# A change to a kernel

A Trainium2 kernel in Tile. Each change is traced through the code before it is run; then its result is given, and at the end why.

## The inputs

From the reference program:

~~~python
D_MODEL = 1024
BATCH = 1
SEQ = 256
DEPTH = 2
GRID_W = 64
CTX_LEN = 256
N_MIXERS = 3
D_FF = 2816
N_MOD = 9
EPS = 1e-6
SSD_D_INNER = 2 * D_MODEL
SSD_HEAD_DIM = 64
SSD_N_HEADS = SSD_D_INNER // SSD_HEAD_DIM
SSD_N_GROUPS = 4
SSD_D_STATE = 128
SSD_CONV_W = 5
SSD_CHUNK = 128
SSD_GN = SSD_N_GROUPS * SSD_D_STATE
SSD_CONV_DIM = SSD_D_INNER + 2 * SSD_GN
SSD_IN_DIM = SSD_D_INNER + SSD_CONV_DIM + 2 * SSD_N_HEADS
POOL_WINDOWS = (2, 4, 8, 16)
POOL_GROUPS = 4
POOL_GROUP_DIM = D_MODEL // POOL_GROUPS
HY_ORDER = 2
HY_SHORT_W = 3
HY_EMB_DIM = 33
HY_BANDS = (HY_EMB_DIM - 1) // 2
HY_FILTER_HIDDEN = 64
HY_MAX_DECAY = math.log(1e-2) / 0.3
HY_MIN_DECAY = math.log(1e-2) / 1.5
kernel_name = "hybrid_ssd_pool_hyena_prefix_dit"
~~~

The reference program's inputs, by name, type and shape:

~~~text
x: float32 [1, 256, 1024]
c: float32 [1, 1024]
ctx: float32 [1, 256, 1024]
c_ctx: float32 [1024]
ada_w: float32 [2, 1024, 9216]
ada_b: float32 [2, 9216]
norm_g: float32 [2, 3, 1024]
ffn_w_gate: float32 [2, 2, 1024, 2816]
ffn_w_up: float32 [2, 2, 1024, 2816]
ffn_w_down: float32 [2, 2, 2816, 1024]
ssd_w_in: float32 [1, 1024, 5184]
ssd_conv_w: float32 [1, 5, 3072]
ssd_conv_b: float32 [1, 3072]
ssd_a_log: float32 [1, 2, 32]
ssd_dt_bias: float32 [1, 2, 32]
ssd_d: float32 [1, 32]
ssd_norm_g: float32 [1, 2048]
ssd_w_out: float32 [1, 2048, 1024]
pool_w: float32 [1, 4, 256, 256]
pool_b: float32 [1, 4, 256]
pool_scale: float32 [1, 1024]
hy_w_in: float32 [0, 1024, 3072]
hy_conv_w: float32 [0, 3, 3072]
hy_conv_b: float32 [0, 3072]
hy_filt_w1: float32 [0, 33, 64]
hy_filt_b1: float32 [0, 64]
hy_filt_w2: float32 [0, 64, 64]
hy_filt_b2: float32 [0, 64]
hy_filt_w3: float32 [0, 64, 4096]
hy_filt_freq: float32 [0, 2, 64]
hy_bias: float32 [0, 2, 1024]
hy_w_out: float32 [0, 1024, 1024]
final_g: float32 [1024]
~~~

## The kernel

This version passes the check below. Parts that the changes do not touch are left out, as marked.

~~~python
from collections import deque
from contextlib import ExitStack
from itertools import chain
import concourse.bass as bass
import concourse.tile as tile
from concourse import mybir
from concourse._compat import with_exitstack
F32 = mybir.dt.float32
F32R = mybir.dt.float32r
BF16 = mybir.dt.bfloat16
AF = mybir.ActivationFunctionType
ALU = mybir.AluOpType
P = 128
D = 1024
KD = D // P
F = 2816
NF = F // P
S = 256
NG = 4
HG = 8
HD = 64
EPS = 1e-6
C_NG = 0
C_FG = C_NG + 48
C_AB = C_FG + 8
C_CW = C_AB + 144
C_CB = C_CW + 120
C_PB = C_CB + 24
C_PS = C_PB + 8
C_DTB = C_PS + 8
C_ALOG = C_DTB + 1
C_DSK = C_ALOG + 64
C_CT = C_DSK + 32
C_END = C_CT + 16
LAT = slice(S, 2 * S)
PSUM_BANKS = {"a": 4, "b": 2, "c0": 1, "c1": 1}
WAVE = (
# ... lines 38 to 40 left out
CELLS = "00 10 01 11 20 02 12 21 22 30 31 32 03 13 23 33 40 41 42 43 50 51 52 04 14 05 15 24 06 07 16 17 25 26 27 34 35 36 37 44 45 46 47 53 54 55 56 57"
POOL_O = (1, 3)
POOL_Z = (1, 3)
POOL_A = ()
ZBUFS = 2
NC0 = 2
PLAN = "ZEAZEEAAEAAEAEEEEEDABBABAZBAEBEBEEEAAEEEDAAZAOABEOBAEEEBOEEEBAEZZBAEDEAAOABABOAOBOBBEEEEAEEEZAEDBABOZABOBOBBOBBOOOOO"
# ... lines 48 to 67 left out
):
    nc = tc.nc
    v, sc, pe, gp = nc.vector, nc.scalar, nc.tensor, nc.gpsimd
    const = ctx.enter_context(tc.tile_pool(name="const", bufs=1))
    xres = ctx.enter_context(tc.tile_pool(name="xres", bufs=1))
    wp = ctx.enter_context(tc.tile_pool(name="wp", bufs=4))
    tp = ctx.enter_context(tc.tile_pool(name="tp", bufs=2))
    small = ctx.enter_context(tc.tile_pool(name="small", bufs=4))
    stu = ctx.enter_context(ExitStack())
    upool = [stu.enter_context(tc.tile_pool(name="u0", bufs=1))]
    ps = ctx.enter_context(tc.tile_pool(name="ps", bufs=8, space=bass.MemoryType.PSUM))
    dram = ctx.enter_context(tc.tile_pool(name="dram", bufs=1, space=bass.MemoryType.DRAM))
    turn = [0]
    def bank(nm, tag):
        if tag == "c":
            turn[0] ^= 1
            tag = f"c{turn[0]}"
        return ps.tile([P, 512], F32, tag=f"ps{tag}", name=nm, bufs=PSUM_BANKS[tag])
    def tmp(nm, tag, n=512):
        return tp.tile([P, 512], F32, tag=f"t{tag}", name=nm)[:, 0:n]
    def f32(ap):
        return ap.bitcast(F32)
    def skip(pool, nbytes):
        pool.tile([P, nbytes // 4], F32, name="skip", tag="skip", bufs=1)
    pk = const.tile([P, C_END], F32, name="pk")
    cb2 = [const.tile([P, D], F32, name=f"cb{i}") for i in range(2)]
    XH = [xres.tile([P, 2 * S], F32, name=f"x{d}") for d in range(KD)]
    X = [t[:, LAT] for t in XH]
    cs = const.tile([P, 4 * P], F32, name="cs")
    ident, tri = cs[:, 0:P], [cs[:, P : 2 * P], cs[:, 2 * P : 3 * P]]
    ones = cs[:, 3 * P : 4 * P]
    gp.memset(ones, 1.0)
    epsc = const.tile([P, 1], F32, name="epsc")
    v.memset(epsc, EPS)
    mhalf = const.tile([P, 4], F32, name="mhalf")
    v.memset(mhalf, -0.5)
    def col(c0, i=0):
        return pk[:, c0 + i : c0 + i + 1]
    M = [const.tile([P, 72, 2], F32, name=f"m{l}") for l in range(2)]
    def ada_tile(l, part, d, who):
        t = part * KD + d
        w = adap[-1].tile([P, D], F32, tag="adaw", name="adaw")
        nc.sync.dma_start(w, ada[l, t])
        for i in who:
            junk = tp.tile([P, D], BF16, tag="td", name="junk")
            v.scalar_tensor_tensor(
                junk, w, 1.0, cb2[i], op0=ALU.mult, op1=ALU.mult, accum_out=M[l][:, t, i : i + 1]
            )
    jobs, adap, pace = deque(), [], [0.0, 0.0]
    def ada_later(l, parts, who):
        for part in parts:
            for d in range(KD):
                jobs.append((l, part, d, who))
    def ada_some():
        pace[1] += pace[0]
        while pace[1] >= 1 and jobs:
            pace[1] -= 1
            ada_tile(*jobs.popleft())
    def ada_need(l, part):
        while any(j[:2] == (l, part) for j in jobs):
            ada_tile(*jobs.popleft())
    def mcol(l, i, part, nm):
        ada_need(l, part)
        o = const.tile([P, KD], F32, name=nm)
        a = part * KD
        b0 = C_AB + 72 * l + a
        v.tensor_tensor(o, M[l][:, a : a + KD, i], pk[:, b0 : b0 + KD], op=ALU.add)
        return o
    def scale_cols(l, i, sub, nm):
        s = mcol(l, i, 3 * sub + 1, nm + "s")
        o = const.tile([P, KD], F32, name=nm + "a")
        g0 = C_NG + (3 * l + sub) * KD
        v.scalar_tensor_tensor(o, s, 1.0, pk[:, g0 : g0 + KD], op0=ALU.add, op1=ALU.mult)
        return o
    def gate_cols(l, i, sub, factor, nm):
        m = mcol(l, i, 3 * sub + 2, nm + "m")
        if factor == 1.0:
            return m
        o = const.tile([P, KD], F32, name=nm + "g")
        v.tensor_scalar(o, m, factor, None, op0=ALU.mult)
        return o
    rings = [wp] * 4
    def wload(src, n=D):
        pool = rings.pop(0)
        rings.append(pool)
        r = pool.tile([P, D], F32, tag="raw", name="raw")
        nc.sync.dma_start(r[:, 0:n], src)
        return pool, r
    def whigh(pool, r, n=D):
        hi = pool.tile([P, D], F32R, tag="hi", name="hi")
        sc.activation(hi[:, 0:n], r[:, 0:n], AF.Copy)
        return hi
    def wlow(pool, r, hi, n=D, sub=None):
        lo = pool.tile([P, D], F32R, tag="lo", name="lo")
        (sub or v).tensor_tensor(lo[:, 0:n], r[:, 0:n], f32(hi[:, 0:n]), op=ALU.subtract)
        return hi, lo
    def wsplit(src, n=D, sub=None):
        pool, r = wload(src, n)
        return wlow(pool, r, whigh(pool, r, n), n, sub)
    def mm3(out, wh, wl, xh, xl, start, stop):
        pe.matmul(out, wh, xh, start=start, stop=False)
        pe.matmul(out, wl, xh, start=False, stop=False)
        pe.matmul(out, wh, xl, start=False, stop=stop)
    def prod(o, w, k, u, tok):
        c = slice(k * P, (k + 1) * P)
        mm3(o, w[0][:, c], w[1][:, c], u[0][k][:, tok], u[1][k][:, tok], k == 0, k == KD - 1)
    class Norm:
        def __init__(self, T):
            self.T, self.acc, self.n = T, None, 0
        def add(self, x):
            self.n += 1
            if self.n == 1:
                self.acc = tp.tile([P, 512], F32, tag="nacc", name="nacc", bufs=1)[:, 0 : self.T]
                sc.activation(self.acc, x, AF.Square)
                return
            q = tmp("nsq", "cd"[self.n % 2], self.T)
            sc.activation(q, x, AF.Square)
            if self.n < KD:
                v.tensor_tensor(self.acc, self.acc, q, op=ALU.add)
            else:
                self.last = q
        def rms(self, beside=lambda i: None):
            n = self.T // P
            p1 = bank("nst", "c")
            for i, q in enumerate((self.acc, self.last)):
# ... lines 193 to 196 left out
                if i == 0:
                    part = small.tile([P, 4], F32, tag="mp", name="mp")[:, 0:n]
                    sc.activation(part, p1[:, 0:n], AF.Identity, scale=1.0 / D, bias=epsc)
            ms = small.tile([P, 4], F32, tag="ms", name="ms")[:, 0:n]
            v.scalar_tensor_tensor(ms, p1[:, 4 : 4 + n], 1.0 / D, part, op0=ALU.mult, op1=ALU.add)
            r = small.tile([P, 4], F32, tag="rs", name="rs")[:, 0:n]
            gp.tensor_tensor(r, ms, mhalf[:, 0:n], op=ALU.pow)
            return r
        def finish(self, beside=lambda i: None):
            n = self.T // P
            r = self.rms(beside)
            beside(2)
            p2 = bank("nbc", "c")
            for j in range(n):
                pe.transpose(p2[:, j * P : (j + 1) * P], r[:, j : j + 1].to_broadcast([P, P]), ident)
            beside(3)
            return p2[:, 0 : self.T]
    def modulate(d, x, rstd, ab, u):
        n = x.shape[-1]
        t = tmp("mt", "a", n)
        v.tensor_tensor(t, x, rstd, op=ALU.mult)
        w = tmp("mu", "b", n)
        for tok, a, b in ab:
            sc.activation(u[0][d][:, tok], t[:, tok], AF.Identity, scale=a, bias=b)
            gp.tensor_scalar(w[:, tok], t[:, tok], a, b, op0=ALU.mult, op1=ALU.add)
        v.tensor_tensor(u[1][d], w, f32(u[0][d]), op=ALU.subtract)
    def utiles(T):
        uh = [upool[0].tile([P, T], F32R, name=f"uh{d}", tag=f"uh{d}") for d in range(KD)]
        ul = [upool[0].tile([P, T], F32R, name=f"ul{d}", tag=f"ul{d}") for d in range(KD)]
        return uh, ul
    ALL = slice(0, 2 * S)
    ONE = slice(0, S)
    def swiglu(l, s, T, product, gated, blocks, hid, nh, done, early):
# ... lines 230 to 232 left out
        def gateup(f):
# ... lines 234 to 241 left out
            a = hid.tile([P, T], F32R, tag="hh", name="hh", bufs=nh)
            sc.activation(a, h, AF.Copy)
            b = hid.tile([P, T], F32R, tag="hl", name="hl", bufs=nh)
# ... lines 245 to 265 left out
    def gate(pg, pu):
        n = pg.shape[-1]
        sg = tmp("sg", "a", n)
        sc.activation(sg, pg, AF.Silu)
        h = tmp("hf", "b", n)
        v.tensor_tensor(h, sg, pu, op=ALU.mult)
        return h
    def axpy(x, p, g):
        v.scalar_tensor_tensor(x, p, g, x, op0=ALU.mult, op1=ALU.add)
    def c1(t, d):
        return t[:, d : d + 1]
    TV, TS, NV = S + 2, 320, 3
    class Scaled:
        def __init__(self, l, sub, hs=None, ls=None):
            self.a = scale_cols(l, 0, sub, f"a{l}{sub}")
            self.b = mcol(l, 0, 3 * sub, f"b{l}{sub}")
            if hs:
                self.h, self.l = hs, ls
                return
            c = slice(0, TV)
            h = vp.tile([P, KD, TS], F32R, tag="vh", name="vh")[:, :, c]
            l = vp.tile([P, KD, TS], F32R, tag="vl", name="vl")[:, :, c]
            self.shift(h[:, :, S:], l[:, :, S:], self.b.unsqueeze(2).to_broadcast([P, KD, 2]))
            self.h, self.l = [h[:, d, :] for d in range(KD)], [l[:, d, :] for d in range(KD)]
        def shift(self, h, l, b):
            sc.activation(h, b, AF.Copy)
            v.tensor_tensor(l, b, f32(h), op=ALU.subtract)
        def add(self, d):
            h, l = self.h[d][:, 0:S], self.l[d][:, 0:S]
            sc.activation(h, X[d], AF.Copy, scale=c1(self.a, d))
            v.scalar_tensor_tensor(l, X[d], c1(self.a, d), f32(h), op0=ALU.mult, op1=ALU.subtract)
        def cell(self, o, w, k):
            c = slice(k * P, (k + 1) * P)
            mm3(o, w[0][:, c], w[1][:, c], self.h[k], self.l[k], k == 0, k == KD - 1)
    skip(upool[0], 128)
    u = utiles(2 * S)
    with ExitStack() as st:
        wp0 = st.enter_context(tc.tile_pool(name="wp0", bufs=2))
        rings.extend([wp0] * 2)
        st2 = ExitStack()
        an0 = st2.enter_context(tc.tile_pool(name="an0", bufs=10))
        adap.append(an0)
        tc.keep_in_program_order(sc.preload_act_table_set("silu_and_others"))
        nc.sync.dma_start(pk, pack)
        nc.sync.dma_start(ident, idn)
        cT = an0.tile([P, KD, 32], F32, name="cT", bufs=1)
        gp.memset(cT, 0.0)
        sc.activation(cT[:, :, 0:2], pk[:, C_CT : C_CT + 16].rearrange("p (k i) -> p k i", i=2), AF.Silu)
        sb1 = an0.tile([P, KD], F32, name="sb1", bufs=1)
        v.tensor_scalar(sb1, pk[:, C_AB + KD : C_AB + 2 * KD], 1.0, None, op0=ALU.add)
        sel = an0.tile([P, 2], F32, name="sel", bufs=1)
        v.tensor_copy(sel, ident[:, 0:2])
        for i in range(1, 4):
            v.tensor_tensor(sel, sel, ident[:, 32 * i : 32 * i + 2], op=ALU.add)
        a00 = an0.tile([P, KD, 2], F32, name="a00", bufs=1)
        b00 = an0.tile([P, KD, 2], F32, name="b00", bufs=1)
        rs, toks, bcs = [], [], []
        ads, prs, xcs, mts, raws, his, ws, outs = [], [], [], [], [], [], [], {}
        def w_X(j):
            lo, hi = XH[2 * j], XH[2 * j + 1]
            nc.sync.dma_start(lo, hx[j * P : (j + 1) * P, 0:512])
            nc.sync.dma_start(hi, hx[j * P : (j + 1) * P, 512:D])
            toks.append((lo, hi, small.tile([P, 2], F32, tag="ss2", name="ss2")))
        def w_v(j):
            lo, hi, ss = toks[j]
            v.scalar_tensor_tensor(
                tmp("jv", "a"), lo, 1.0 / D, lo, op0=ALU.mult, op1=ALU.mult, accum_out=ss[:, 0:1]
            )
        def w_q(j):
            lo, hi, ss = toks[j]
            sc.activation(tmp("ja", "b"), hi, AF.Square, scale=D**-0.5, accum_out=ss[:, 1:2])
        def w_z(j):
            ss = toks[j][2]
            v.tensor_scalar(ss[:, 0:1], ss[:, 0:1], ss[:, 1:2], EPS, op0=ALU.add, op1=ALU.add)
        def w_r(j):
            r = small.tile([P, 1], F32, tag="rs1", name="rs1")
            gp.tensor_tensor(r, toks[j][2][:, 0:1], mhalf[:, 0:1], op=ALU.pow)
            rs.append(r)
        def w_s(i):
            x = XH[2 * (i % 4) + i // 4]
            v.tensor_scalar(x, x, rs[i % 4], None, op0=ALU.mult)
        def w_b(j):
            o = bank("bc", "a")
            for i in range(4):
                k = 4 * j + i
                pe.transpose(o[:, i * P : (i + 1) * P], cT[:, k % KD, k // KD : k // KD + 1].to_broadcast([P, P]), ident)
            bcs.append(o)
        def w_B(j):
            sc.activation(cb2[j // 2][:, (j % 2) * 512 : (j % 2 + 1) * 512], bcs[j], AF.Copy)
        prt = bank("pr", "c0")
        def w_A(d):
            for i in range(2):
                w = an0.tile([P, D], F32, tag="adan", name="adan")
                nc.sync.dma_start(w, adan[d][:, i * D : (i + 1) * D])
                ads.append(w)
        def w_c(d):
            pr = prt[:, d % 2 * S : (d % 2 + 1) * S]
            for k in range(KD):
                j = 32 * (k % 4)
                w = ads[2 * d + k // 4][:, k % 4 * S : (k % 4 + 1) * S]
                pe.matmul(pr[j : j + 32, :], cT[:, k, :], w, start=k < 4, stop=k >= 4)
            prs.append([pr])
        def w_R(d):
            row = an0.tile([P, S], F32, tag="row", name="row", bufs=2)
            sc.activation(row, prs[d][0], AF.Copy)
            prs[d].append(row)
        def w_e(d):
            pr, row = prs[d]
            for i in range(2):
                pe.matmul(pr[:, 2 * i : 2 * i + 2], row[:, i * P : (i + 1) * P], sel, start=True, stop=True)
        def w_f(d):
            pr = prs[d][0]
            v.tensor_scalar(
                a00[:, d, :], pr[:, 0:2], sb1[:, d : d + 1], pk[:, C_NG + d : C_NG + d + 1],
                op0=ALU.add, op1=ALU.mult,
            )
            v.tensor_scalar(b00[:, d, :], pr[:, 2:4], col(C_AB, d), None, op0=ALU.add)
        def w_t(d):
            assert at["s"] >= 4 + d // 4 * 4
            x = bank("xc", "c1")
            for j in range(4):
                c = slice(d % 4 * P, (d % 4 + 1) * P)
                pe.transpose(x[:, j * P : (j + 1) * P], XH[2 * j + d // 4][:, c], ident)
            xcs.append(x)
        def w_m(d):
            assert len(xcs) > d and at["f"] > d
            x = xcs[d]
            t = tmp("mt", "a")
            for tok, i in ((ONE, 1), (LAT, 0)):
                a, b = a00[:, d, i : i + 1], b00[:, d, i : i + 1]
                v.tensor_scalar(t[:, tok], x[:, tok], a, b, op0=ALU.mult, op1=ALU.add)
            mts.append(t)
        def w_u(d):
            sc.activation(u[0][d], mts[d], AF.Copy)
        def w_n(d):
            v.tensor_tensor(u[1][d], mts[d], f32(u[0][d]), op=ALU.subtract)
        def w_L(i):
            raws.append(wload(wgu[0, 0, i % 2, i // 2]))
        def w_h(i):
            his.append(whigh(*raws[i]))
        def w_k(i):
            ws.append(wlow(*raws[i], his[i]))
        def w_p(i):
            b, k = (int(c) for c in CELLS.split()[i])
            assert at["k"] > b and at["n"] > k
            if k == 0:
                outs[b] = bank("gu", "a" if b < 4 else "b")
            prod(outs[b], ws[b], k, u, ALL)
        steps = {
# ... lines 415 to 423 left out
        st2.close()
        later = deque((XH[d], hxT[d * P : (d + 1) * P, :]) for d in range(KD))
        later.append((cs[:, P : 3 * P], tris))
        adap.append(st.enter_context(tc.tile_pool(name="ada0", bufs=3)))
        hid = st.enter_context(tc.tile_pool(name="fh0", bufs=1))
# ... lines 429 to 435 left out
        def done(d, o, last):
            if not gates:
                gates.extend([gate_cols(0, 1, 0, 0.5, "g00c"), gate_cols(0, 0, 0, 0.5, "g00x")])
            axpy(XH[d][:, ONE], o[:, ONE], c1(gates[0], d))
            axpy(X[d], o[:, LAT], c1(gates[1], d))
            if last:
                nrm.add(XH[d])
                if not vecs:
                    uh, ul = utiles(2 * S)
                    hs, ls = (
                        [hid.tile([P, 2 * S], F32R, tag=t, name=t, bufs=9) for i in range(3)] for t in ("hh", "hl")
                    )
                    vecs.append(Scaled(0, 1, [t[:, 0:TV] for t in hs + uh[3:]], [t[:, 0:TV] for t in ls + ul[3:]]))
                vec = vecs[0]
                vec.shift(vec.h[d][:, S:], vec.l[d][:, S:], c1(vec.b, d).to_broadcast([P, 2]))
                vec.add(d)
        def product(f, i):
            w = wsplit(wgu[0, 0, i, f])
            if later:
                nc.sync.dma_start(*later.popleft())
            o = bank("gu", "a")
            for k in range(KD):
                prod(o, w, k, u, ALL)
            return o
        def gated(f, pg, pu):
            return gate(pg, pu)
        swiglu(0, 0, 2 * S, product, gated, (8, 8, 6), hid, 9, done, early)
        assert not jobs
        ws = [wsplit(win[20 + g]) for g in range(NC0)]
        oc = [bank("oc", "b")[:, 0:TV] for g in range(NC0)]
        cells = [[], [(0, k) for k in range(4)], [(0, 4), (0, 5), (0, 6), (1, 0), (1, 1)]]
        cells.append([(1, 2), (1, 3), (1, 4), (1, 5), (1, 6), (0, 7), (1, 7)])
        def beside(i):
            for g, k in cells[i]:
                vecs[0].cell(oc[g], ws[g], k)
        rstd = nrm.finish(beside)
    rings[:] = [wp] * 4
    with ExitStack() as st:
        scp = st.enter_context(tc.tile_pool(name="scp", bufs=1))
        sd = st.enter_context(tc.tile_pool(name="sd", bufs=2))
        skip(scp, 128)
        u = utiles(2 * S)
        a = [vecs[0].a, scale_cols(0, 1, 1, "a011")]
        b = [vecs[0].b, mcol(0, 1, 3, "b011")]
        m5 = gate_cols(0, 0, 1, 1.0, "g01x")
        hw = scp.tile([P, 144], F32, name="hw")
        v.tensor_scalar(hw, pk[:, C_CW : C_CW + 144], 0.5, None, op0=ALU.mult)
        for d in range(KD):
            modulate(d, XH[d], rstd, [(ONE, c1(a[1], d), c1(b[1], d)), (LAT, c1(a[0], d), c1(b[0], d))], u)
        def inproj(t, sub, lat_only=False):
            ws = wsplit(win[t], sub=sub)
            tok = LAT if lat_only else ALL
            o = bank("ip", "a")[:, tok]
            for k in range(KD):
                prod(o, ws, k, u, tok)
            return o
        def inproj_many(ts):
            ws = [wsplit(win[t]) for t in ts]
            os_ = [bank("ip", "a") for t in ts]
            for k in range(KD):
                for w, o in zip(ws, os_):
                    prod(o, w, k, u, ALL)
            return os_
        def conv(o, t, out):
            n = o.shape[-1]
            ov = o.rearrange("p (s t) -> p s t", t=S)
            a = tp.tile([P, 512], F32, tag="ca", name="ca", bufs=2)[:, 0:n]
            avw = a.rearrange("p (s t) -> p s t", t=S)
            sc.activation(a, o, AF.Identity, scale=hw[:, 5 * t + 2 : 5 * t + 3], bias=hw[:, 120 + t : 121 + t])
            for k in (0, 1, 3, 4):
                off = k - 2
# ... lines 507 to 510 left out
                )
            th = tmp("cth", "d", n)
            sc.activation(th, a, AF.Tanh)
            v.scalar_tensor_tensor(out, th, 1.0, a, op0=ALU.add, op1=ALU.mult)
        def tokens_first(src, dst):
            pt = bank("ptr", "b")
            for j in range(4):
                pe.transpose(pt[:, j * P : (j + 1) * P], src[:, j * P : (j + 1) * P], ident)
            sc.activation(dst, pt.rearrange("p (j c) -> p j c", c=P), AF.Copy)
        def bc8(ap):
            return ap.unsqueeze(2).to_broadcast([P, HG, HD])
        def h8(ap):
            return ap.rearrange("p (h x) -> p h x", x=HD)
        CTs = [XH[d][:, ONE] for d in (2, 3, 6, 7)]
        def scale_c(g):
            bias = small.tile([P, 1], F32, tag="bias", name="bias")
            sc.activation(bias, oc[g][:, S : S + 1], AF.Copy)
            v.tensor_tensor(CTs[g], oc[g][:, 0:S], rbc, op=ALU.mult)
            sc.activation(CTs[g], CTs[g], AF.Identity, bias=bias)
        def stage_a(g, ready, A):
            order = [16 + g, 4 * g, 20 + g, 4 * g + 1, 4 * g + 2, 4 * g + 3]
            if g < NC0:
                ready[20 + g] = CTs[g]
            A["CT"] = CTs[g]
            A["Bt"] = sd.tile([P, 4, P], F32, tag="Bt", name="Bt")
            A["xt"] = sd.tile([P, 4, 512], F32, tag="xt", name="xt")
            wait = []
            def flush():
                for src, dst in wait:
                    tokens_first(src, dst)
                wait.clear()
            for t in order:
                lat_only = t == 20 + g
                o = ready.pop(t) if t in ready else inproj(t, gp if order.index(t) in POOL_A else None, lat_only)
                flush()
                if lat_only:
                    conv(o, t, A["CT"])
                elif t == 16 + g:
                    A["BT"] = sd.tile([P, 512], F32, tag="BT", name="BT", bufs=1)
                    conv(o, t, A["BT"])
                    wait.append((A["BT"], A["Bt"]))
                else:
                    q = t - 4 * g
                    xs = sd.tile([P, 512], F32, tag="xs", name="xs")
                    conv(o, t, xs)
                    wait.append((xs, A["xt"][:, :, q * P : (q + 1) * P]))
                yield
            flush()
            yield
        def decays(g, EM):
            for d in range(2):
                h0 = 32 * d + HG * g
                em = sd.tile([P, HG, 2, P], F32, tag="em", name="em")
                src = acd[h0 : h0 + HG, :].rearrange("h t -> (h t)").unsqueeze(0).to_broadcast([P, HG * S])
                nc.sync.dma_start(em.rearrange("p h j t -> p (h j t)"), src)
                EM.append(em)
            yield
            for d in range(2):
                for h in range(HG):
                    e = EM[d][:, h]
                    hc = 32 * d + HG * g + h
                    for j in range(2):
                        if h % 2 == 0:
                            v.tensor_scalar(
                                e[:, j, :], e[:, j, :], ac[:, 2 + j, hc : hc + 1], qs[:, j, hc : hc + 1],
                                op0=ALU.min, op1=ALU.add,
                            )
                        else:
                            sc.activation(e[:, j, :], e[:, j, :], AF.Relu, scale=-1.0, bias=ac[:, 2 + j, hc : hc + 1])
                    if h % 2:
                        sc.activation(EM[d][:, h - 1], EM[d][:, h - 1], AF.Exp)
                        for j in range(2):
                            sc.activation(e[:, j, :], e[:, j, :], AF.Exp, scale=-1.0, bias=ld[:, j, hc : hc + 1])
                        yield
        def decays_cb(g, A, EM):
            BT, CT = A["BT"], A["CT"]
            pcb = bank("pcb", "b")
            for j in range(2):
                pe.matmul(
                    pcb[:, j * P : (j + 1) * P], BT[:, S + j * P : S + (j + 1) * P], CT[:, j * P : (j + 1) * P],
                    start=True, stop=True,
                )
            cbs = []
            for d in range(2):
                cbm = XH[d][:, ONE].rearrange("p (j t) -> p j t", t=P)
                cbs.append(cbm)
                v.tensor_tensor(
                    cbm, pcb[:, 0:S].rearrange("p (j t) -> p j t", t=P),
                    tri[d].unsqueeze(1).to_broadcast([P, 2, P]), op=ALU.mult,
                )
            for j in range(2):
                for d in range(2):
                    cbm = cbs[d]
                    e = EM[d][:, :, j, :]
                    v.tensor_tensor(e, e, cbm[:, j, :].unsqueeze(1).to_broadcast([P, HG, P]), op=ALU.mult)
                gp.tensor_tensor(EM[0][:, :, j, :], EM[0][:, :, j, :], EM[1][:, :, j, :], op=ALU.add)
            yield
        def stage_z(g, zs):
            pz = [bank("pz", "a") for j in range(2)]
            for kp in range(4):
                wh, wl = wsplit(wz[g, kp], sub=gp if kp in POOL_Z else None)
                for k in (2 * kp, 2 * kp + 1):
                    c = slice((k % 2) * 512, (k % 2) * 512 + 512)
                    for j in range(2):
                        tcol = slice(S + j * P, S + (j + 1) * P)
                        pe.matmul(pz[j], u[0][k][:, tcol], wh[:, c], start=k == 0, stop=False)
                        pe.matmul(pz[j], u[0][k][:, tcol], wl[:, c], start=False, stop=False)
                        pe.matmul(pz[j], u[1][k][:, tcol], wh[:, c], start=False, stop=k == KD - 1)
                if kp == 1:
                    yield
            for j in range(2):
                th = tmp("zth", "c")
                sc.activation(th, pz[j], AF.Tanh, scale=0.5)
                t = sd.tile([P, 512], F32, tag="zs", name="zs", bufs=ZBUFS)
                v.scalar_tensor_tensor(t, th, 1.0, pz[j], op0=ALU.add, op1=ALU.mult)
                zs.append(t)
            yield
        def stage_b(g, A, EM, zs):
            CT, Bt, xt = A["CT"], A["Bt"], A["xt"]
            hin = []
            for d in range(2):
                hs = slice(32 * d + HG * g, 32 * d + HG * g + HG)
                ph = bank("ph", "c")
                for j in range(2):
                    x2 = tmp("x2", "a")
                    v.tensor_tensor(h8(x2), h8(xt[:, j, :]), bc8(w2[:, j, hs]), op=ALU.mult)
                    pe.matmul(ph, Bt[:, j, :], x2, start=j == 0, stop=j == 1)
                h0 = sd.tile([P, 512], F32, tag="h0", name="h0")
                sc.activation(h0, ph, AF.Copy)
                j = 2 + d
                x2 = tmp("x2", "a")
                v.tensor_tensor(h8(x2), h8(xt[:, j, :]), bc8(w2[:, j, hs]), op=ALU.mult)
                p1 = bank("p1", "c")
                pe.matmul(p1, Bt[:, j, :], x2, start=True, stop=True)
                h1 = sd.tile([P, 512], F32, tag="h1", name="h1")
                gp.tensor_tensor(h8(h1), h8(h0), bc8(eL[:, hs]), op=ALU.mult)
                v.tensor_tensor(h1, h1, p1, op=ALU.add)
                hin.append((h0, h1))
                yield
            gn = [XH[4 + i][:, ONE] for i in range(2)]
            for i in range(2):
                c0 = g * 512 + i * S
                nc.sync.dma_start(gn[i], gnorm[:, c0 : c0 + S].to_broadcast([P, S]))
            ys = []
            for j in range(2):
                xl = xt[:, 2 + j, :]
                y = sd.tile([P, 512], F32, tag="y", name="y")
                gp.tensor_tensor(h8(y), h8(xl), bc8(pk[:, C_DSK + HG * g : C_DSK + HG * g + HG]), op=ALU.mult)
                py = bank("py", "c")
                for h in range(HG):
                    hc = slice(h * HD, (h + 1) * HD)
                    pe.matmul(py[:, hc], EM[0][:, h, j, :], xl[:, hc], start=True, stop=True)
                v.tensor_tensor(y, y, py, op=ALU.add)
                for d in range(2):
                    po = bank("po", "c")
                    pe.matmul(po, CT[:, j * P : (j + 1) * P], hin[d][0 if j == d else 1], start=True, stop=True)
                    hs = slice(32 * d + HG * g, 32 * d + HG * g + HG)
                    t = tmp("yo", "b")
                    v.tensor_tensor(h8(t), h8(po), bc8(ea[:, j, hs]), op=ALU.mult)
                    v.tensor_tensor(y, y, t, op=ALU.add)
                gp.tensor_tensor(y, y, zs[j], op=ALU.mult)
                th = tmp("zsq", "c")
                ss = small.tile([P, 1], F32, tag="ss", name="ss")
                sc.activation(th, y, AF.Square, accum_out=ss)
                ms = small.tile([P, 1], F32, tag="ms1", name="ms1")
                sc.activation(ms, ss, AF.Identity, scale=0.25 / 512, bias=epsc)
                r = small.tile([P, 1], F32, tag="rs1", name="rs1")
                gp.tensor_tensor(r, ms, mhalf[:, 0:1], op=ALU.pow)
                r2 = small.tile([P, 1], F32, tag="rs2", name="rs2")
                v.tensor_scalar(r2, r, 0.5, None, op0=ALU.mult)
                for i in range(2):
                    c = slice(i * S, (i + 1) * S)
                    v.scalar_tensor_tensor(y[:, c], y[:, c], r2, gn[i], op0=ALU.mult, op1=ALU.mult)
                ys.append(y)
                yield
            yh = sd.tile([P, 4, S], F32R, tag="yh", name="yh", bufs=1)
            yl = sd.tile([P, 4, S], F32R, tag="yl", name="yl", bufs=1)
            A["y"] = yh, yl
            for j in range(2):
                pt = bank("pyt", "b")
                for i in range(4):
                    pe.transpose(pt[:, i * P : (i + 1) * P], ys[j][:, i * P : (i + 1) * P], ident)
                pv = pt.rearrange("p (i t) -> p i t", t=P)
                c = slice(j * P, (j + 1) * P)
                sc.activation(yh[:, :, c], pv, AF.Copy)
                v.tensor_tensor(yl[:, :, c], pv, f32(yh[:, :, c]), op=ALU.subtract)
                yield
        def stage_o(g, A):
            yh, yl = A["y"]
            for d2 in range(KD // 2):
                wh, wl = wsplit(wout[g, d2], sub=gp if d2 in POOL_O else None)
                for q in range(2):
                    d = 2 * d2 + q
                    o = bank("op", "a")[:, 0:S]
                    for i in range(4):
                        c = slice((4 * q + i) * P, (4 * q + i + 1) * P)
                        mm3(o, wh[:, c], wl[:, c], yh[:, i, :], yl[:, i, :], i == 0, i == 3)
                    axpy(X[d], o, c1(m5, d))
                    if g == NG - 1:
                        nrm.add(X[d])
                yield
        rbc = tmp("rbc", "c", S)
        sc.activation(rbc, rstd[:, LAT], AF.Copy)
        for g in range(NC0):
            scale_c(g)
# ... lines 716 to 718 left out
        o = ready.pop(24)
        raw = tmp("dtr", "c")
        sc.activation(raw, o, AF.Identity, bias=col(C_DTB))
        ptr = bank("dtt", "b")
        for j in range(4):
            pe.transpose(ptr[:, j * P : (j + 1) * P], raw[:, j * P : (j + 1) * P], ident)
        ptk = ptr.rearrange("p (j c) -> p j c", c=P)[:, :, 64:128]
        def t64(nm, tag):
            return tmp(nm, tag, 256).rearrange("p (j c) -> p j c", c=64)
        dtk = scp.tile([P, 4, 64], F32, name="dtk")
        e, w, nr, ln = t64("dte", "a"), t64("dtw", "a"), t64("dtn", "b"), t64("dtl", "b")
        sc.activation(e, ptk, AF.Abs)
        sc.activation(e, e, AF.Exp, scale=-1.0)
        v.tensor_scalar(w, e, 1.0, None, op0=ALU.add)
        v.scalar_tensor_tensor(nr, w, -1.0, e, op0=ALU.add, op1=ALU.subtract)
        sc.activation(ln, w, AF.Ln)
        sc.activation(w, ln, AF.Exp, scale=-1.0)
        v.tensor_tensor(nr, nr, w, op=ALU.mult)
        v.tensor_tensor(ln, ln, nr, op=ALU.subtract)
        v.scalar_tensor_tensor(dtk, ptk, 0.0, ln, op0=ALU.max, op1=ALU.add)
        Ab = scp.tile([P, 64], F32, name="Ab")
        sc.activation(Ab, pk[:, C_ALOG : C_ALOG + 64], AF.Exp)
        dtA = scp.tile([P, 4, 64], F32, name="dtA")
        v.scalar_tensor_tensor(
            dtA, dtk, -1.0, Ab.unsqueeze(1).to_broadcast([P, 4, 64]), op0=ALU.mult, op1=ALU.mult
        )
        pr = bank("par", "b")
        for j in range(2):
            for d in range(2):
                pe.matmul(
                    pr[32 * d : 32 * d + 32, j * P : (j + 1) * P],
                    dtA[:, 2 + j, 32 * d : 32 * d + 32], tri[d], start=True, stop=True,
                )
        acr = tmp("acr", "d", S)[0:64, :]
        sc.activation(acr, pr[0:64, 0:S], AF.Copy)
        acd = dram.tile([64, S], F32, name="acd")
        nc.sync.dma_start(acd, acr)
        pac, pto = bank("pac", "c"), bank("pto", "c")
        pav = pac[:, 0:256].rearrange("p (j c) -> p j c", c=64)
        for d in range(2):
            c = slice(32 * d, 32 * d + 32)
            pe.matmul(pav[:, :, c], tri[d], dtA[:, :, c], start=True, stop=True)
        pe.matmul(pto[:, 0:256], ones, dtA.rearrange("p j c -> p (j c)"), start=True, stop=True)
        ac = scp.tile([P, 4, 64], F32, name="ac")
        to = t64("to", "c")
        v.tensor_copy(ac, pav)
        v.tensor_copy(to, pto[:, 0:256].rearrange("p (j c) -> p j c", c=64))
        ea = scp.tile([P, 2, 64], F32, name="ea")
        sc.activation(ea, ac[:, 2:4, :], AF.Exp)
        ld = scp.tile([P, 2, 64], F32, name="ld")
        v.tensor_scalar(ld, dtk[:, 2:4, :], 1e-37, None, op0=ALU.max)
        sc.activation(ld, ld, AF.Ln)
        qs = scp.tile([P, 2, 64], F32, name="qs")
        v.tensor_tensor(qs, ld, ac[:, 2:4, :], op=ALU.subtract)
        w2 = scp.tile([P, 4, 64], F32, name="w2")
        v.tensor_tensor(w2, to, ac, op=ALU.subtract)
        for j, d, k in ((0, 0, 1), (1, 1, 0)):
            c = slice(32 * d, 32 * d + 32)
            v.tensor_tensor(w2[:, j, c], w2[:, j, c], to[:, k, c], op=ALU.add)
        sc.activation(w2, w2, AF.Exp)
        v.tensor_tensor(w2, w2, dtk, op=ALU.mult)
        eL = scp.tile([P, 64], F32, name="eL")
        for d in range(2):
            c = slice(32 * d, 32 * d + 32)
            sc.activation(eL[:, c], to[:, 2 + d, c], AF.Exp)
        nrm = Norm(S)
        A, EM, zs = ([t() for g in range(NG)] for t in (dict, list, list))
        steps = {
            "A": (stage_a(g, ready if g == 0 else {}, A[g]) for g in range(NG)),
            "E": (decays(g, EM[g]) for g in range(NG)),
            "D": (decays_cb(g, A[g], EM[g]) for g in range(NG)),
            "Z": (stage_z(g, zs[g]) for g in range(NG)),
            "B": (stage_b(g, A[g], EM[g], zs[g]) for g in range(NG)),
            "O": (stage_o(g, A[g]) for g in range(NG)),
        }
        steps = {what: chain.from_iterable(gens) for what, gens in steps.items()}
        at = dict.fromkeys(steps, 0)
        for what in PLAN:
            g = at["D"]
            assert what != "D" or at["E"] >= 9 * g + 9 and at["A"] >= 7 * g + 3
            assert what != "B" or at["B"] < 6 * g and at["A"] >= at["B"] // 6 * 7 + 7
            assert what != "O" or at["B"] >= at["O"] // 4 * 6 + 6
            next(steps[what])
            at[what] += 1
        assert all(next(gen, None) is None for gen in steps.values())
    stu.close()
    st3 = ctx.enter_context(ExitStack())
    wp1 = st3.enter_context(tc.tile_pool(name="wp1", bufs=2))
    skip(wp1, 128)
    rings.extend([wp1] * 2)
    vp = st3.enter_context(tc.tile_pool(name="vp", bufs=1))
    skip(vp, 192)
    work = st3.enter_context(tc.tile_pool(name="fw1", bufs=1))
    adap.append(st3.enter_context(tc.tile_pool(name="ada1", bufs=2)))
    def ffn(l, s, sub, nrm, vec, nxt_vec):
        ws = [wsplit(wgu[l, s, i % 2, i // 2]) for i in range(2 * NV)]
        rbc = vp.tile([P, S], F32, tag="rbc", name="rbc")
        sc.activation(rbc, nrm.finish(), AF.Copy)
        us = [t[:, 0:S] for t in vec.h], [t[:, 0:S] for t in vec.l]
        rows = [XH[k][:, ONE] for k in range(KD)]
        def product(f, i):
            w = ws.pop(0) if ws else wsplit(wgu[l, s, i, f])
            o = bank("gu", "a")[:, 0 : TV if f < NV else S]
            last = (f, i) == (NV - 1, 1)
            if last:
                ws.extend(wsplit(wgu[l, s, j, NV]) for j in range(2))
            for k in range(KD):
                if f < NV:
                    vec.cell(o, w, k)
                else:
                    prod(o, w, k, us, ONE)
                if last:
                    sc.activation(us[0][k], rows[k], AF.Copy)
                    v.tensor_tensor(us[1][k], rows[k], f32(us[0][k]), op=ALU.subtract)
            return o
        def gated(f, pg, pu):
            if f >= NV:
                return gate(pg, pu)
            bias = small.tile([P, 2], F32, tag="bias", name="bias")
            t = tmp("sg", "a", S)
            h = tmp("hf", "b", S)
            for i, (p, o) in enumerate(((pg, t), (pu, h))):
                sc.activation(bias[:, i : i + 1], p[:, S : S + 1], AF.Copy)
                v.tensor_tensor(o, p[:, 0:S], rbc, op=ALU.mult)
            sc.activation(t, t, AF.Silu, bias=bias[:, 0:1])
            v.scalar_tensor_tensor(h, h, bias[:, 1:2], t, op0=ALU.add, op1=ALU.mult)
            return h
        outs = [bank("gu", "a")[:, 0:TV] for i in range(4)]
        for k in range(KD):
            for w, o in zip(ws, outs):
                vec.cell(o, w, k)
        del ws[0:4]
        for k in range(KD):
            v.tensor_tensor(rows[k], X[k], rbc, op=ALU.mult)
            gp.tensor_scalar(rows[k], rows[k], c1(vec.a, k), c1(vec.b, k), op0=ALU.mult, op1=ALU.add)
        early = {f: outs[2 * f : 2 * f + 2] for f in range(2)}
        gates, vn = [], []
        nxt = Norm(S)
        def done(d, o, last):
            if not gates:
                gates.append(gate_cols(l, 0, sub, 0.5, f"gf{l}{sub}"))
                vn.append(nxt_vec and Scaled(*nxt_vec))
            axpy(X[d], o, c1(gates[0], d))
            nxt.add(X[d])
            if nxt_vec:
                vn[0].add(d)
        with ExitStack() as sh:
            hid = sh.enter_context(tc.tile_pool(name="fh1", bufs=1))
# ... lines 867 to 878 left out
    gs = const.tile([P, KD], F32, name="gs")
    v.tensor_tensor(gs, g5, pk[:, C_PS : C_PS + KD], op=ALU.mult)
    gb = const.tile([P, KD], F32, name="gb")
    v.tensor_tensor(gb, gs, pk[:, C_PB : C_PB + KD], op=ALU.mult)
    pw = [wsplit(poolw[gg]) for gg in range(2)]
    pm = [wsplit(pmat[gg]) for gg in range(2)]
    def channels(o, g, col_of):
        for ct in range(2):
            c = slice((2 * (g % 2) + ct) * S, (2 * (g % 2) + ct + 1) * S)
            wh, wl = pw[g // 2]
            k = 2 * g + ct
            mm3(o, col_of(vec.h, k), col_of(vec.l, k), wh[:, c], wl[:, c], ct == 0, ct == 1)
    bq = []
    for g in range(NG):
        o = bank("pq", "b")[:, 0:S]
        channels(o, g, lambda t, k: t[k][:, S : S + 1].to_broadcast([P, P]))
        t = XH[g][:, ONE]
        sc.activation(t, o, AF.Copy)
        bq.append(t)
    rtok = nrm.rms()
    pq = {}
    for g in range(NG):
        for j in range(2):
            pq[g, j] = o = bank("pq", "ab"[g % 2])[:, 0:S]
            channels(o, g, lambda t, k: t[k][:, j * P : (j + 1) * P])
    nrm = Norm(S)
    vec = Scaled(1, 2)
    for g in range(NG):
        qh, ql = [], []
        for j in range(2):
            q = tmp("q", "b", S)
            v.scalar_tensor_tensor(q, pq[g, j], rtok[:, j : j + 1], bq[g], op0=ALU.mult, op1=ALU.add)
            a = work.tile([P, S], F32R, tag="qh", name="qh", bufs=3)
            sc.activation(a, q, AF.Copy)
            b = work.tile([P, S], F32R, tag="ql", name="ql", bufs=3)
            v.tensor_tensor(b, q, f32(a), op=ALU.subtract)
            qh.append(a)
            ql.append(b)
        for dd in range(2):
            d = 2 * g + dd
            o = bank("pp", "c")[:, 0:S]
            pmh, pml = pm[g // 2]
            for j in range(2):
                c = slice((2 * (g % 2) + j) * S, (2 * (g % 2) + j + 1) * S)
                dc = slice(dd * P, (dd + 1) * P)
                mm3(o, qh[j][:, dc], ql[j][:, dc], pmh[:, c], pml[:, c], j == 0, j == 1)
            t = tmp("pt", "d", S)
            sc.activation(t, o, AF.Identity, scale=c1(gs, d), bias=c1(gb, d))
            v.tensor_tensor(X[d], X[d], t, op=ALU.add)
            nrm.add(X[d])
# ... lines 929 to 931 left out
    for d2 in range(KD // 2):
        o = tp.tile([P, 2, S], F32, tag="t" + "abcd"[d2], name="ot")
        for q in range(2):
            d = 2 * d2 + q
            v.scalar_tensor_tensor(o[:, q, :], X[d], col(C_FG, d), rstd, op0=ALU.mult, op1=ALU.mult)
        nc.sync.dma_start(outT[2 * d2 * P : (2 * d2 + 2) * P, :].rearrange("(q p) t -> p q t", p=P), o)
def _layout(inputs):
    import numpy as np
    a = {k: np.asarray(x) for k, x in inputs.items()}
    f = np.float32
    def cols(x):
        return x.reshape(-1, P).T
    def tiles(w, nk):
        n = w.shape[1] // P
        return w.reshape(nk, P, n, P).transpose(2, 1, 0, 3).reshape(n, P, nk * P)
# ... lines 947 to 962 left out
    ).astype(f)
    pm = np.zeros((NG, S, S))
    rows, width = S // 64, 64
    for g, w in enumerate((2, 4, 8, 16)):
        def box(n):
            p = np.arange(n)
            hi, lo = np.minimum(p + w - w // 2, n), np.maximum(p - w // 2, 0)
            return ((p[None, :] >= lo[:, None]) & (p[None, :] < hi[:, None])) / (hi - lo)[:, None]
        pm[g] = np.kron(box(rows), box(width)) - np.eye(S)
    pmat = pm.transpose(0, 2, 1).reshape(2, 2, 2, P, S).transpose(0, 3, 1, 2, 4).reshape(2, P, 4 * S).astype(f)
    w_in = a["ssd_w_in"][0]
    wgu = np.stack(
# ... lines 975 to 994 left out
def kernel(**inputs):
    import numpy as _np
    import concourse.bacc as _bacc
    import concourse.tile as _tile
    from concourse import mybir as _mybir
    from concourse.bass_utils import run_bass_kernel_spmd as _run
    nc = _bacc.Bacc("TRN2", target_bir_lowering=False, num_devices=1)
    arrays, args = {}, []
    for name, a in _layout(inputs).items():
        a = _np.ascontiguousarray(a)
        arrays[f"in_{name}_dram"] = a
        args.append(nc.dram_tensor(f"in_{name}_dram", a.shape, _mybir.dt.from_np(a.dtype), kind="ExternalInput").ap())
    args.append(nc.dram_tensor("out_0_dram", (D, S), _mybir.dt.float32, kind="ExternalOutput").ap())
# ... lines 1008 to 1012 left out
~~~

## The check

Each version is built for the chip and then run in the instruction-level simulator with its race detector on. The run must end, and the outputs must be finite and agree with the reference within bounds. A version can fail by a data race, a semaphore race, a deadlock, NaN or inf, wrong values, a read of memory that it has not written, or a refusal by the build. The simulator fills memory that was never written with NaN and refuses most reads of bytes that still belong to an earlier tile. Tile gives a tile its slot at its first write; tiles of one tag take their slots in the order in which the code first writes them, while other ready work may be reordered; a deadlock over slots is found when the kernel is built.

## Change 1, to the kernel above

~~~diff
--- before.py
+++ after.py
@@ -570,17 +570,8 @@
                     e = EM[d][:, h]
                     hc = 32 * d + HG * g + h
                     for j in range(2):
-                        if h % 2 == 0:
-                            v.tensor_scalar(
-                                e[:, j, :], e[:, j, :], ac[:, 2 + j, hc : hc + 1], qs[:, j, hc : hc + 1],
-                                op0=ALU.min, op1=ALU.add,
-                            )
-                        else:
-                            sc.activation(e[:, j, :], e[:, j, :], AF.Relu, scale=-1.0, bias=ac[:, 2 + j, hc : hc + 1])
+                        sc.activation(e[:, j, :], e[:, j, :], AF.Exp, bias=qs[:, j, hc : hc + 1])
                     if h % 2:
-                        sc.activation(EM[d][:, h - 1], EM[d][:, h - 1], AF.Exp)
-                        for j in range(2):
-                            sc.activation(e[:, j, :], e[:, j, :], AF.Exp, scale=-1.0, bias=ld[:, j, hc : hc + 1])
                         yield
         def decays_cb(g, A, EM):
             BT, CT = A["BT"], A["CT"]
@@ -590,20 +581,26 @@
                     pcb[:, j * P : (j + 1) * P], BT[:, S + j * P : S + (j + 1) * P], CT[:, j * P : (j + 1) * P],
                     start=True, stop=True,
                 )
-            cbs = []
-            for d in range(2):
-                cbm = XH[d][:, ONE].rearrange("p (j t) -> p j t", t=P)
-                cbs.append(cbm)
-                v.tensor_tensor(
-                    cbm, pcb[:, 0:S].rearrange("p (j t) -> p j t", t=P),
-                    tri[d].unsqueeze(1).to_broadcast([P, 2, P]), op=ALU.mult,
+            pe.transpose(pcb[:, S : S + P], above, ident)
+            below = pcb[:, S : S + P].bitcast(mybir.dt.int32).unsqueeze(1).to_broadcast([P, HG, P])
+            dg = small.tile([P, 2], F32, tag="dg", name="dg")
+            co = small.tile([P, 2, HG], F32, tag="co", name="co")
+            A["co"] = co
+            for j in range(2):
+                v.scalar_tensor_tensor(
+                    tmp("jd", "a", P), pcb[:, j * P : (j + 1) * P], 1.0, ident, op0=ALU.mult, op1=ALU.mult,
+                    accum_out=dg[:, j : j + 1],
+                )
+                v.scalar_tensor_tensor(
+                    co[:, j, :], dtk[:, 2 + j, 32 + HG * g : 32 + HG * g + HG], dg[:, j : j + 1],
+                    pk[:, C_DSK + HG * g : C_DSK + HG * g + HG], op0=ALU.mult, op1=ALU.add,
                 )
             for j in range(2):
-                for d in range(2):
-                    cbm = cbs[d]
-                    e = EM[d][:, :, j, :]
-                    v.tensor_tensor(e, e, cbm[:, j, :].unsqueeze(1).to_broadcast([P, HG, P]), op=ALU.mult)
-                gp.tensor_tensor(EM[0][:, :, j, :], EM[0][:, :, j, :], EM[1][:, :, j, :], op=ALU.add)
+                e = EM[0][:, :, j, :]
+                v.copy_predicated(e, below, EM[1][:, :, j, :])
+                v.tensor_tensor(
+                    e, e, pcb[:, j * P : (j + 1) * P].unsqueeze(1).to_broadcast([P, HG, P]), op=ALU.mult
+                )
             yield
         def stage_z(g, zs):
             pz = [bank("pz", "a") for j in range(2)]
@@ -655,7 +652,7 @@
             for j in range(2):
                 xl = xt[:, 2 + j, :]
                 y = sd.tile([P, 512], F32, tag="y", name="y")
-                gp.tensor_tensor(h8(y), h8(xl), bc8(pk[:, C_DSK + HG * g : C_DSK + HG * g + HG]), op=ALU.mult)
+                gp.tensor_tensor(h8(y), h8(xl), bc8(A["co"][:, j, :]), op=ALU.mult)
                 py = bank("py", "c")
                 for h in range(HG):
                     hc = slice(h * HD, (h + 1) * HD)
@@ -777,6 +774,8 @@
             v.tensor_tensor(w2[:, j, c], w2[:, j, c], to[:, k, c], op=ALU.add)
         sc.activation(w2, w2, AF.Exp)
         v.tensor_tensor(w2, w2, dtk, op=ALU.mult)
+        above = scp.tile([P, P], F32, name="above")
+        v.tensor_tensor(above, tri[0], ident, op=ALU.subtract)
         eL = scp.tile([P, 64], F32, name="eL")
         for d in range(2):
             c = slice(32 * d, 32 * d + 32)
~~~

### Trace

**Step 1, the diff in order.**
- `decays`: min/add, Relu and the two closing Exps are replaced by one `sc.activation(..., AF.Exp, bias=qs[:, j, hc : hc + 1])` per (h, j), in place on `em`. The yield stays under `if h % 2`.
- `decays_cb`, first part: the two masked `cbm` copies in `XH[0]`, `XH[1]` go. New are a transpose of `above` into `pcb[:, S : S + P]` (tag psb), an int32 view `below`, small tiles `dg` and `co`, and a scratch `jd` (tag ta).
- `decays_cb`, last part: two mask multiplies and a GpSimd add per j become `copy_predicated` plus one multiply by raw `pcb`.
- `stage_b`: the skip factor changes from `pk[C_DSK...]` to `A["co"][:, j, :]`.
- Setup: `above` in scp, 512 bytes, is `tri[0]` minus `ident`.

**Step 2, the algebra of one decay cell.** `em` holds the cumulative sum at token t on every partition s. `qs = ld - ac[:, 2:4, :]`, so the new value is exp(ac_t - ac_s + ln dt_s). The old even-h form was exp(min(ac_t, ac_s) + ln dt_s - ac_s), and the odd-h form was exp(-relu(ac_s - ac_t) + ln dt_s). In the valid triangle, ac_t <= ac_s, both agree with the new form. Only the other triangle, unclamped now, differs.

The index `hc = 32 * d + HG * g + h` is 0 for g=0, d=0, h=0, 35 for g=0, d=1, h=3, and 63 for the last trip; `qs` has 64 columns. Yields per group are 1 + 2*4 = 9, as `at["E"] >= 9 * g + 9` requires.

**Step 3, does the mask pick the right triangle?** `pe.matmul(pr[32 * d ...], dtA..., tri[d])` forms sum over s of dtA[s] * tri[d][s, t]. Direction 0 runs forward: its adjustment `(0, 0, 1)` adds chunk 1's total to chunk 0, and `hin[0][0]` serves j=0. Thus `tri[0][s, t]` is 1 for s <= t, and `above` is 1 for s < t. The transpose puts above[t, s] at [s, t], which is 1 exactly for t < s. There `copy_predicated` takes EM[1], the reverse direction, whose valid set is t <= s. The array fill is in `_layout`, left out, but its use fixes the orientation.

As int32, 1.0 is 0x3f800000, nonzero, and 0.0 is zero; 1-1 and 0-0 both give +0. The predicate is clean.

**Step 4, the diagonal.** Formerly both directions contributed at t = s, giving CB_ss*(dt0_s + dt1_s). After the select only dt0 remains there. `dg[:, j]` sums pcb*ident along the row, giving CB_ss. `co` then becomes dtk[:, 2 + j, 32 + HG*g ...] * dg + D. The offset 32 is direction 1, and for g=3 the slice is 56:64 of 64. Multiplying `xl` on partition s by `co` restores dt1_s*CB_ss*x_s. Exact diagonal decay is exp(0), up to rounding of `ac` between its two forms. The total is right.

**Step 5, PSUM.** `pcb` columns 0:128 and 128:256 are matmuls with start and stop; columns 256:384 take the transpose. Does its bit clear harm columns 0:256? The Trainium skill's PSUM page says only bits are cleared, never data, and nothing accumulates here afterwards. The tile is one 2 KiB bank and 384 columns fit. PE writes come before the DVE reads through tracked dependencies on the same tile, so no bank collision remains.

Each VectorE instruction has at most one PSUM tensor: `pcb` with `ident`, the mask with SBUF data, and `e` with `pcb`. That meets the one-PSUM-input limit. All SBUF inputs start at partition 0, so the quadrant rule is met. GpSimd no longer takes part in this stage and never touches `pcb`.

**Step 6, names and lifetimes.** `above`, `dtk` and `ident` are all written before the PLAN loop starts the generators, and `tri` by the DMA in `later`. `A["co"]` is stored at D, while B asserts `at["A"]` and also `at["B"] < 6 * g` with `g = at["D"]`. Is D of g always before B of g? The PLAN opening "...EEEEEDABBABAZB" places the first D before the first B, with the second D ("BEBEEEAAEEED") inside group 0's run of B steps. The third D falls after six "B" and early group 1 ones, and the fourth likewise before group 3's. Counting B up to D: two: 0 + B,B,B,B,B,B = 6 at the second D. Thus group 1's first B follows it. The old code also needed EM finished at the same place.

`co` and `dg` have 4 slots for 4 groups, so neither ever waits for a slot. `jd` is dead after its write, so its ta slot frees at once and cannot form a cycle.

**Step 7, correction on PLAN.** Step 6 left the third and fourth D uncounted. After the second D come "AAZAOABEOBAEEEBOEEEBAEZZBAED": B occurs five times, total 11, so group 1 is still running when group 2's D comes. After it, "EAAOABABOAOBOBBEEEEAEEEZAED" has B at five places, total 16 before group 3's D, below 18. `A["co"]` is always set before use.

**Step 8, space.** At the scp phase, in bytes padded to 32:
- const: 1920 + 8192 + 2048 + 64 + 1152 + 32 columns*32 = 14400.
- xres 16384; wp 4*3*4096 = 49152; tp 16384 + 2048 + 4096 = 22528; small 9 tags*128 = 1152.
- u0 32896; scp 6848; sd 57344 + 2048 + 8192 = 67584.

The sum is 210944. Added: `above` 512, `dg` 128, `co` 256, giving 211840 against about 208 KiB. It fits by about 1,000 as far as printed. The first FFN phase is 103616 + 106624 + 384 = 210624, also inside. The last phase depends on a left-out `nh`.

**Step 9, the lost clamp.** For t < s in direction 0, ac_t - ac_s is positive, up to the sum of dt*A over 127 tokens. Above about 88 the fp32 Exp gives +inf. Can inf reach arithmetic? In EM[0] the t < s cells are exactly those overwritten by `v.copy_predicated(e, below, EM[1][:, :, j, :])`. In EM[1] the t > s cells, which may be inf, are never selected. The following multiply sees finite cells only. With the former multiply by a zero mask this would be inf*0 = NaN; selection avoids it.

What remains is an inf resting in `em`. Whether the drawn `A_log` and dt reach that size, and whether a transient inf counts, the printed lines do not settle. The stated requirement concerns the outputs.

**Step 10, ordering.** ACT's Exps on `em`, the DVE select and multiply, then the PE read of `EM[0][:, h, j, :]` are all tile accesses, which Tile orders. The `dg` accumulator read as the next instruction's pointer scalar is the stale-read case the Trainium skill's VectorE page warns of; it needs a semaphore, and Tile emits it from the tracked tile `dg`.

**Step 11, weighing.** Algebra, masks, banks, lifetimes and space all close. The riskiest new access is the unclamped Exp in the unused triangle, closed for the outputs by the `copy_predicated` line. A transient inf being refused is the main remaining risk, with the tight space second. The forecast is a pass, with moderate confidence.

Verdict before the run: it passes the check (chance of passing: 62 in 100).

### Result

The version produced NaN or inf.

~~~text
NonfiniteError: dt.float32@em_3577_set+1280:[[2048, 128], [1, 128]]_acted has 639 nonfinite elements, 3.900146484375%
~~~

## Trying a fix

Step 9 found it. In `em`, row 2048 and offset 1280 mean h=5, j=0; 639 of 16384 cells are nonfinite as the bias-only `AF.Exp` writes them, before `copy_predicated`. Each exponent needs its bound before Exp, in both directions; `min` with `ac` leaves valid cells alone.

~~~diff
--- before.py
+++ after.py
@@ -571,5 +571,9 @@
                     hc = 32 * d + HG * g + h
                     for j in range(2):
-                        sc.activation(e[:, j, :], e[:, j, :], AF.Exp, bias=qs[:, j, hc : hc + 1])
+                        v.tensor_scalar(
+                            e[:, j, :], e[:, j, :], ac[:, 2 + j, hc : hc + 1], qs[:, j, hc : hc + 1],
+                            op0=ALU.min, op1=ALU.add,
+                        )
+                        sc.activation(e[:, j, :], e[:, j, :], AF.Exp)
                     if h % 2:
                         yield
~~~

After `min` and the add of `qs`, every exponent is at most about `ld`, so Exp stays near or below dt in both triangles. Even h used this form in the passing kernel. No tile or yield is added, so space and PLAN counts stand. The select, the diagonal in `co` and the int32 mask read from PSUM may not have run before the stop; they are the main remaining risk, with rounding of odd h behind them. Chance of passing: 85 in 100.

The patched version passed the check.

The run confirms that bounding every exponent before Exp ends the failure, and that the select, the mask in PSUM and the diagonal in `co` give accepted values; the patched version was not run on a chip. It removes the overflow in `em`, which the check refuses, but the select already kept those cells out of the outputs, so it quiets the check rather than mending a wrong output. It adds no order beyond the data's own. It gives up the fold of `qs` into the Exp's bias and takes back the removal of `min`, now for odd h too. No other printed place needs mending.

## Why change 1 failed

The deciding rule comes from the message and the check's own text: a nonfinite result of the activation itself is refused, even where a later select drops it. Before the change, `op0=ALU.min` for even h and `AF.Relu` for odd h kept every exponent at or below ln dt_s. Which direction overflowed is not named.

On a chip (not run) the code before the patch overwrites the bad half of direction 0 and never selects that of direction 1, so finite outputs are likely and only the checker objects.

The trace in hindsight. Step 9 found the place and let it go. It wrote of "an inf resting in `em`", then closed on "The stated requirement concerns the outputs." That was assumed: the check lists "NaN or inf" as a failure by itself, beside its demand that the outputs be finite.

The size was also left open with "the printed lines do not settle". The removed lines were evidence: a kernel that multiplies by the zeros of `tri[d]` afterwards has to keep its exponents bounded. Dropping the bounds made overflow the main hazard; step 11 ranked the refusal of a transient inf first among the risks that remained, but still forecast a pass.

Step 11's "closed for the outputs by the `copy_predicated` line" answers a narrower question than the check asks. Step 6 left the third and fourth D uncounted, and step 7 counted them. Step 6 also wrongly placed the second D inside group 0's run of B steps; by its own count of 6, that D comes after all six of them. The counts 6, 11 and 16 hold, as do the 211840 bytes of step 8.

To carry over. When a change removes a clamp in front of Exp and relies on a later select to drop the unused half, check the range of every element Exp writes, since this check refuses inf on the way; bounding each exponent before Exp avoids it.
